# A change to a kernel

A Trainium2 kernel in raw Bass. Each change is traced through the code before it is run; then its result is given, and at the end why.

## The inputs

From the reference program:

~~~python
D_MODEL = 1024
BATCH = 1
SEQ = 512
DEPTH = 2
HEAD_DIM = 64
GROUP_HEADS = 4
GROUP_WIDTH = GROUP_HEADS * HEAD_DIM
N_MIXERS = 4
MIX_WIDTH = N_MIXERS * GROUP_WIDTH
DIFF_HALF = HEAD_DIM // 2
MLSTM_CHUNK = 64
MLSTM_CONV = 4
HGRN_KEY = 64
HGRN_CHUNK = 16
NSA_KV_DIM = HEAD_DIM
CMP_LEN = 32
CMP_STRIDE = 16
SEL_BLOCK = 64
SEL_TOPK = 16
WINDOW = 512
Q_BLOCK = 128
N_GROUPS = 4
EXPERTS_PER_GROUP = 8
TOPK_IN_GROUP = 2
D_EXPERT = 256
EPS = 1e-6
NEG_INF = -1e30
LB_FLOOR = 1e-30
F32 = jnp.float32
IN_WIDTHS = (
    GROUP_WIDTH, GROUP_WIDTH, GROUP_WIDTH,
    GROUP_WIDTH, GROUP_WIDTH, GROUP_WIDTH, GROUP_HEADS, GROUP_HEADS, GROUP_WIDTH,
    GROUP_HEADS * HGRN_KEY, GROUP_HEADS * HGRN_KEY, GROUP_WIDTH, GROUP_WIDTH,
    GROUP_WIDTH, 6 * NSA_KV_DIM, 3 * GROUP_HEADS,
)
IN_COLS = sum(IN_WIDTHS)
kernel_name = "hymba_style_diffattn_mlstm_hgrn2_nsa_hmoe"
~~~

The reference program's inputs, by name, type and shape:

~~~text
x: float32 [1, 512, 1024]
norm_mix: float32 [2, 1024]
norm_ffn: float32 [2, 1024]
w_in: float32 [2, 1024, 3476]
w_out: float32 [2, 1024, 1024]
diff_q_gain: float32 [2, 32]
diff_k_gain: float32 [2, 32]
diff_lambda: float32 [2, 4, 32]
diff_sub_gain: float32 [2, 4, 64]
mlstm_conv: float32 [2, 4, 512]
mlstm_gate_bias: float32 [2, 2, 4]
mlstm_out_gain: float32 [2, 4, 64]
hgrn_lower_bounds: float32 [2, 256]
hgrn_out_gain: float32 [2, 4, 64]
nsa_cmp_pos: float32 [2, 2, 32, 64]
nsa_cmp_w1: float32 [2, 2, 2048, 64]
nsa_cmp_w2: float32 [2, 2, 64, 64]
nsa_q_gain: float32 [2, 64]
nsa_k_gain: float32 [2, 3, 64]
nsa_out_gain: float32 [2, 4, 64]
moe_w_group: float32 [2, 1024, 4]
moe_b_group: float32 [2, 4]
moe_w_expert: float32 [2, 1024, 32]
moe_b_expert: float32 [2, 32]
moe_w_gate: float32 [2, 4, 8, 1024, 256]
moe_w_up: float32 [2, 4, 8, 1024, 256]
moe_w_down: float32 [2, 4, 8, 256, 1024]
~~~

## The kernel

This version passes the check below. Parts that the changes do not touch are left out, as marked.

~~~python
import math
from contextlib import ExitStack
import numpy as np
import concourse.bass as bass
from concourse import mybir
F32 = mybir.dt.float32
I32 = mybir.dt.int32
ALU = mybir.AluOpType
ACT = mybir.ActivationFunctionType
AX = mybir.AxisListType
LAYERS, SEQ, DIM = 2, 512, 1024
P = 128
NC = SEQ // P
KD = DIM // P
HEADS, HD = 4, 64
GW = HEADS * HD
HALF = HD // 2
IN_COLS = 3476
EPS = 1e-6
NEG = -1e30
CMP_LEN, CMP_STRIDE = 32, 16
NCMP = (SEQ - CMP_LEN) // CMP_STRIDE + 1
EXPERTS, GROUPS, PER_GROUP, FF = 32, 4, 8, 256
HB = 32
NB = SEQ // HB
LEVELS = 5
LN_SPLIT = 2.0 ** 50
AQ, AK, AV, BV, BI, BF, BO, CI, CG, DQ, KS, VS, KW, VW, DG, PW = (
    0, 256, 512, 768, 1024, 1028, 1032, 1288, 1544, 1800, 2056, 2120, 2184, 2248, 2312, 2324)
W_IN = [(0, 512), (2824, 384), (3208, 268), (512, 256), (768, 512), (1800, 512), (1280, 260), (1540, 260),
        (2312, 512)]
PROJ = [
# ... lines 33 to 42 left out
LOADS = len(W_IN) + 2
R_DQ, R_DK, R_NQ, R_NK, R_OG, R_BG, R_BE, R_LAM, RW = 0, 32, 64, 128, 320, 1344, 1348, 1380, 1508
C_NM, C_NF, C_CONV, C_POS, C_LB, C_GB, CW = 0, 8, 16, 32, 64, 68, 70
K_ID, K_LVL, K_CAUS, K_CMPB, K_CMPV, K_SEG, K_IOTA, KW_ALL = (
    0, 128, 896, 1024, 1520, 1644, 2156, 2164)
MAPS = []
# ... lines 49 to 54 left out
ITERS = [(m, c) for m in range(len(MAPS)) for c in range(NC)]
ST = 1200
MOE_UNROLL = 2
MOE_TILES = 12 * MOE_UNROLL
MOE_TURNS = EXPERTS // MOE_UNROLL
WOFF = [0, 512, 896, 1152]
ROOTS = 5
# ... lines 62 to 71 left out
def psum_plan():
    at, n = {}, 0
    def add(key):
        nonlocal n
        at[key] = n
        n += 1
    for l in range(LAYERS):
# ... lines 79 to 100 left out
        for kind, i in attention_order():
# ... lines 102 to 129 left out
        at[(l, "moe")] = n
        n += MOE_TILES * MOE_TURNS
    return at
class Steps:
    def __init__(self, eng, own):
        self.eng, self.own, self.n = eng, own, {}
    def count(self, ins, sem):
        ins.then_inc(sem, 1)
        self.n[id(sem)] = self.n.get(id(sem), 0) + 1
        return self.n[id(sem)]
    def then(self, ins, sem=None):
        sem = self.own if sem is None else sem
        self.eng.wait_ge(sem, self.count(ins, sem))
def build(nc, d, out):
    ctx = ExitStack()
    with ctx:
        def sb(name, shape, dt=F32):
            return ctx.enter_context(nc.sbuf_tensor(name, shape, dt))
        def sem(name):
            return ctx.enter_context(nc.semaphore(name))
        X = sb("X", [P, NC, DIM])
        hT = sb("hT", [P, KD, SEQ])
        K = sb("K", [P, KW_ALL])
        R = sb("R", [P, RW])
        C = sb("C", [P, CW])
        M = sb("area", [P, 39008])
        st = sb("stats", [P, ST])
        def area(a, shape):
            n = int(np.prod(shape))
            v = M[:, a:a + n]
            if len(shape) == 2:
                v = v.rearrange("p (a b) -> p a b", a=shape[0])
            if len(shape) == 3:
                v = v.rearrange("p (a b c) -> p a b c", a=shape[0], b=shape[1])
            return v
        tok = area(0, [NC, DIM])
        Pn = area(4096, [NC, PW])
        wring = area(13392, [2, KD, 512])
        bias = area(21584, [8, 512])
        QKT = area(25680, [8, SEQ])
# ... lines 170 to 181 left out
        WT = area(25680, [2, 1280])
        D = area(28240, [2, SEQ])
        E = area(35932, [2, SEQ])
# ... lines 185 to 191 left out
        A = area(31836, [HEADS, SEQ])
        St = area(21584, [2, 16, P])
        ering = area(0, [2, 6144])
        h2n = area(24576, [NC, DIM])
        actT = area(28672, [2, 2, SEQ])
        sil = area(30720, [2, SEQ])
        wr = area(31744, [KD, 36])
        rt = area(32100, [NC, 36])
        ident = K[:, K_ID:K_ID + P]
        caus = K[:, K_CAUS:K_CAUS + P]
        psum = [ctx.enter_context(nc.psum_tensor(f"bank{i}", [P, 512], F32)) for i in range(8)]
        at = psum_plan()
        at_st = [0]
        def small(*shape):
            n = int(np.prod(shape))
            v = st[:, at_st[0]:at_st[0] + n]
            at_st[0] += n
            if len(shape) == 2:
                v = v.rearrange("p (a b) -> p a b", a=shape[0])
            if len(shape) == 3:
                v = v.rearrange("p (a b c) -> p a b c", a=shape[0], b=shape[1])
            return v
# ... lines 214 to 223 left out
        rbest, rsecond, rmark, gprob, rx1 = (small(NC) for _ in range(5))
        ghot, rx0 = small(NC, GROUPS), small(NC, GROUPS)
        hot1, hot2, l8 = (small(NC, PER_GROUP) for _ in range(3))
        rx = (rx0, rx1)
        gate = small(NC, GROUPS, PER_GROUP)
        assert at_st[0] <= ST
        names = """h2_ready const_in x_in par_in w1_in bias_in wr_in out_done
# ... lines 231 to 234 left out
        full = [sem(f"bank_full{i}") for i in range(8)]
        free = [sem(f"bank_free{i}") for i in range(8)]
        w_in_sem = [sem(f"w_in{i}") for i in range(2)]
        e_in = [sem(f"expert_in{i}") for i in range(MOE_UNROLL)]
        def take(eng, key):
            n = at[key]
            if n >= 8:
                eng.wait_ge(free[n % 8], n // 8)
            return psum[n % 8]
        def filled(ins, key):
            ins.then_inc(full[at[key] % 8], 1)
        def ready(eng, key):
            n = at[key]
            eng.wait_ge(full[n % 8], n // 8 + 1)
            return psum[n % 8]
        def release(ins, key):
            ins.then_inc(free[at[key] % 8], 1)
        def copied(eng, key):
            n = at[key]
            eng.wait_ge(free[n % 8], n // 8 + 1)
        def experts_done(eng, l):
            n = at[(l, "moe")] + MOE_TILES - 1
            eng.wait_ge(free[n % 8], n // 8 + 1 + MOE_TILES // 8 * (MOE_TURNS - 1))
        def x_ready(eng, l):
            if l:
                experts_done(eng, l - 1)
            else:
                eng.wait_ge(s["x_in"], 16)
        PTILES = []
        for g, parts in enumerate(PROJ):
            for kind, a, n, what in parts:
                for c in range(NC if kind == "n" else 1):
                    PTILES.append((g, kind, a, n, what, c, what == "kv" or len(PTILES) % 2 == 1))
        def ptile(l, g, kind, what, c):
            return (l, "pn", g, c) if kind == "n" else (l, "pt", what)
        LAST_OF = {g: ptile(0, *[(t[0], t[1], t[4], t[5]) for t in PTILES if t[0] == g][-1])[1:]
# ... lines 271 to 275 left out
        block = ctx.enter_context(nc.Block())
        @block.sync
        def _(sp):
            sp.dma_start(X[:, :, :], d["x"].rearrange("(c p) n -> p c n", p=P)).then_inc(s["x_in"], 16)
            sp.dma_start(K[:, :], d["constants"]).then_inc(s["const_in"], 16)
            def load_expert(l, e, u):
                for n, name in enumerate(("moe_w_gate", "moe_w_up")):
                    sp.dma_start(ering[:, u, 2048 * n:2048 * n + 2048].rearrange("p (k f) -> p k f", k=KD),
                                 d[name][l, bass.ds(e, 1)].rearrange("e (k p) f -> p (e k) f", p=P)) \
                        .then_inc(e_in[u], 16)
                sp.dma_start(ering[:, u, 4096:6144].rearrange("p (k f) -> p k f", k=2),
                             d["moe_w_down"][l, bass.ds(e, 1)].rearrange("e (k p) f -> p (e k) f", p=P)) \
                    .then_inc(e_in[u], 16)
            for l in range(LAYERS):
                if l:
                    experts_done(sp, l - 1)
                sp.dma_start(R[:, :], d["rows"][l:l + 1, :].to_broadcast([P, RW])).then_inc(s["par_in"], 16)
                sp.dma_start(C[:, :], d["columns"][l]).then_inc(s["par_in"], 16)
                for n in range(LOADS):
                    j = l * LOADS + n
                    if n >= 2:
                        ready(sp, (l,) + LAST_OF[n - 2])
                    if n < len(W_IN):
                        a, w = W_IN[n]
                        src = d["w_in"][l, :, a:a + w].rearrange("(k p) n -> p k n", p=P)
                    else:
                        w = 512
                        a = 512 * (n - len(W_IN))
                        src = d["w_out"][l, :, a:a + w].rearrange("(k p) n -> p k n", p=P)
                    sp.dma_start(wring[:, j % 2, :, 0:w], src).then_inc(w_in_sem[j % 2], 16)
                    if n == 1:
                        for i in range(2):
                            sp.dma_start(w1[:, i], d["nsa_cmp_w1"][l, i].rearrange("(j p) m -> p j m", p=P)) \
                                .then_inc(s["w1_in"], 16)
                        sp.dma_start(w2[0:HD, :, :], d["nsa_cmp_w2"][l].rearrange("j k m -> k j m")) \
                            .then_inc(s["w1_in"], 16)
                        sp.dma_start(bias[:, :, :], d["alibi"].rearrange("p (n m) -> p n m", n=8)) \
                            .then_inc(s["bias_in"], 16)
                copied(sp, (l, "wo", NC - 1, 1))
                sp.dma_start(wr[:, :, 0:GROUPS], d["moe_w_group"][l].rearrange("(k p) n -> p k n", p=P)) \
                    .then_inc(s["wr_in"], 16)
                sp.dma_start(wr[:, :, GROUPS:], d["moe_w_expert"][l].rearrange("(k p) n -> p k n", p=P)) \
                    .then_inc(s["wr_in"], 16)
                base = at[(l, "moe")]
                for u in range(MOE_UNROLL):
                    load_expert(l, u, u)
                with sp.Fori(0, MOE_TURNS - 1) as turn:
                    for u in range(MOE_UNROLL):
                        n = base + 12 * u + 11
                        sp.wait_ge(full[n % 8], turn * (MOE_TILES // 8) + n // 8 + 1)
                        load_expert(l, turn * MOE_UNROLL + MOE_UNROLL + u, u)
            experts_done(sp, LAYERS - 1)
            sp.dma_start(out.rearrange("(c p) n -> p c n", p=P), X[:, :, :]).then_inc(s["out_done"], 16)
            sp.wait_ge(s["out_done"], 16)
        @block.tensor
        def _(pe):
            def to_channels(l, name, src):
                for k in range(KD):
                    t = take(pe, (l, name, k))
# ... lines 335 to 337 left out
            def loaded(j):
                pe.wait_ge(w_in_sem[j % 2], 16 * (j // 2 + 1))
# ... lines 340 to 496 left out
            def experts(l):
                base = at[(l, "moe")]
                per = MOE_TILES // 8
                with pe.Fori(0, MOE_TURNS) as turn:
                    for u in range(MOE_UNROLL):
                        w = ering[:, u, :]
                        pe.wait_ge(e_in[u], turn * 48 + 48 * (l * MOE_TURNS + 1))
                        for j in range(4):
                            n = base + 12 * u + j
                            pe.wait_ge(free[n % 8], turn * per + n // 8)
                            t = psum[n % 8]
                            fh, gu = j // 2, j % 2
                            for k in range(KD):
                                a = 2048 * gu + FF * k + P * fh
                                last = pe.matmul(t[:, :], w[:, a:a + P], hT[:, k, :],
                                                 start=(k == 0), stop=(k == KD - 1))
                            last.then_inc(full[n % 8], 1)
                        for j in (1, 3):
                            n = base + 12 * u + j
                            pe.wait_ge(free[n % 8], turn * per + n // 8 + 1)
                        for j in range(8):
                            n = base + 12 * u + 4 + j
                            pe.wait_ge(free[n % 8], turn * per + n // 8)
                            t = psum[n % 8]
                            c, dh = j // 2, j % 2
                            for k in range(2):
                                last = pe.matmul(t[:, :], actT[:, u, k, c * P:(c + 1) * P],
                                                 w[:, 4096 + 1024 * k + 512 * dh:4096 + 1024 * k + 512 * dh + 512],
                                                 start=(k == 0), stop=(k == 1))
                            last.then_inc(full[n % 8], 1)
            pe.wait_ge(s["const_in"], 16)
            for l in range(LAYERS):
                pe.wait_ge(s["h_ready"], l + 1)
# ... lines 530 to 559 left out
                for k in range(KD):
                    copied(pe, (l, "h2", k))
                pe.wait_ge(s["wr_in"], 32 * (l + 1))
                t = take(pe, (l, "rt"))
                for c in range(NC):
# ... lines 565 to 568 left out
                experts(l)
        @block.scalar
        def _(act):
# ... lines 572 to 575 left out
            def root(l, u, a):
                act.wait_ge(s["mean"], ROOTS * l + u + 1)
                act.activation(a, a, ACT.Sqrt).then_inc(s["root"], 1)
            def evens(l, name, col):
                for k in range(0, KD, 2):
                    t = ready(act, (l, name, k))
# ... lines 582 to 586 left out
            act.wait_ge(s["const_in"], 16)
            for l in range(LAYERS):
                x_ready(act, l)
                squares(l, tok)
                root(l, 0, ms[:, 0:NC])
                act.wait_ge(s["par_in"], 32 * (l + 1))
                evens(l, "ht", C_NM)
                for g, kind, a, n, what, c, vector in PTILES:
# ... lines 595 to 682 left out
                base = at[(l, "moe")]
                per = MOE_TILES // 8
                with act.Fori(0, MOE_TURNS) as turn:
                    for u in range(MOE_UNROLL):
                        for fh in range(2):
                            n = base + 12 * u + 2 * fh
                            p = n + 1 - 12
                            act.wait_ge(free[p % 8], turn * per + p // 8 + 1)
                            act.wait_ge(full[n % 8], turn * per + n // 8 + 1)
                            act.activation(sil[:, fh, :], psum[n % 8][:, :], ACT.Silu).then_inc(free[n % 8], 1)
        @block.vector
        def _(dve):
# ... lines 695 to 714 left out
            def mul(o, a, c):
                return dve.tensor_tensor(o, a, c, ALU.mult)
# ... lines 717 to 1013 left out
            def route(l):
                t = ready(dve, (l, "rt"))
                release(dve.tensor_tensor(rt[:, :, :], t[:, 0:36 * NC].rearrange("p (c n) -> p c n", c=NC),
                                          R[:, R_BG:R_BG + 36].rearrange("p (o n) -> p o n", o=1)
                                          .to_broadcast([P, NC, 36]), ALU.add), (l, "rt"))
                copied(dve, (l, "rt"))
                desc = K[:, K_IOTA:K_IOTA + PER_GROUP].rearrange("p (o n) -> p o n", o=1)
                def col(v, n):
                    return v.rearrange("p (c o) -> p c o", o=1).to_broadcast([P, NC, n])
                def first_best(v, n, best, hot):
                    then(dve.tensor_reduce(best, v, AX.X, ALU.max))
                    then(dve.tensor_tensor(hot, v, col(best, n), ALU.is_equal))
                    then(mul(hot, hot, desc[:, :, PER_GROUP - n:].to_broadcast([P, NC, n])))
                    then(dve.tensor_reduce(rmark, hot, AX.X, ALU.max))
                    then(dve.tensor_tensor(hot, hot, col(rmark, n), ALU.is_equal))
                first_best(rt[:, :, 0:GROUPS], GROUPS, rbest, ghot)
                dve.tensor_tensor(rx[0], rt[:, :, 0:GROUPS], col(rbest, GROUPS), ALU.subtract).then_inc(s["rt_x"], 1)
                dve.wait_ge(s["rt_e"], 2 * l + 1)
                then(dve.tensor_reduce(gprob, rx[0], AX.X, ALU.add))
                then(dve.reciprocal(gprob, gprob))
                gh4 = ghot.rearrange("p c (g o) -> p c g o", o=1).to_broadcast([P, NC, GROUPS, PER_GROUP])
                then(mul(gate[:, :, :, :], rt[:, :, GROUPS:].rearrange("p c (g e) -> p c g e", g=GROUPS), gh4))
                then(dve.tensor_reduce(l8, gate[:, :, :, :].rearrange("p c g e -> p c e g"), AX.X, ALU.add))
                first_best(l8, PER_GROUP, rbest, hot1)
                then(dve.scalar_tensor_tensor(l8, hot1, -3e38, l8, ALU.mult, ALU.add))
                first_best(l8, PER_GROUP, rsecond, hot2)
                dve.tensor_tensor(rx[1], rsecond, rbest, ALU.subtract).then_inc(s["rt_x"], 1)
                dve.wait_ge(s["rt_e"], 2 * l + 2)
                then(dve.tensor_scalar(rbest, rx[1], 1.0, None, ALU.add))
                then(dve.reciprocal(rbest, rbest))
                then(mul(gprob, gprob, rbest))
                then(mul(rx[1], rx[1], gprob))
                then(mul(hot1, hot1, col(gprob, PER_GROUP)))
                then(mul(hot2, hot2, col(rx[1], PER_GROUP)))
                then(dve.tensor_tensor(hot1, hot1, hot2, ALU.add))
                h4 = hot1.rearrange("p c (o e) -> p c o e", o=1).to_broadcast([P, NC, GROUPS, PER_GROUP])
                then(mul(gate[:, :, :, :], h4, gh4))
            def experts(l):
                base = at[(l, "moe")]
                per = MOE_TILES // 8
                G = gate[:, :, :, :].rearrange("p c g e -> p c (g e)")
                with dve.Fori(0, MOE_TURNS) as turn:
                    for u in range(MOE_UNROLL):
                        for fh in range(2):
                            n = base + 12 * u + 2 * fh
                            dve.wait_ge(free[n % 8], turn * per + n // 8 + 1)
                            dve.wait_ge(full[(n + 1) % 8], turn * per + (n + 1) // 8 + 1)
                            mul(actT[:, u, fh, :], sil[:, fh, :], psum[(n + 1) % 8][:, :]) \
                                .then_inc(free[(n + 1) % 8], 1)
                        for j in range(8):
                            n = base + 12 * u + 4 + j
                            c, dh = j // 2, j % 2
                            dve.wait_ge(full[n % 8], turn * per + n // 8 + 1)
                            x = X[:, c, 512 * dh:512 * dh + 512]
                            dve.scalar_tensor_tensor(x, psum[n % 8][:, :],
                                                     G[:, c, bass.ds(turn * MOE_UNROLL + u, 1)], x,
                                                     ALU.mult, ALU.add).then_inc(free[n % 8], 1)
            dve.wait_ge(s["const_in"], 16)
            for l in range(LAYERS):
                x_ready(dve, l)
                normalise(l, 0, tok, s["h_ready"])
                dve.wait_ge(s["par_in"], 32 * (l + 1))
                odds(l, "ht", C_NM)
                for g, kind, a, n, what, c, vector in PTILES:
# ... lines 1078 to 1111 left out
_NAMED = ["x", "w_in", "w_out", "nsa_cmp_w1", "nsa_cmp_w2", "moe_w_group", "moe_w_expert",
          "moe_w_gate", "moe_w_up", "moe_w_down"]
def _constants():
# ... lines 1115 to 1118 left out
    s_, t_ = p[:, None], p[None, :]
# ... lines 1120 to 1126 left out
    tokens = P * np.arange(NC)[None, :, None] + p[:, None, None]
# ... lines 1128 to 1135 left out
    d = (p[:, None] + (SEQ - P) - np.arange(SEQ)[None, :]).astype(np.float32)
# ... lines 1137 to 1151 left out
def kernel(**inputs):
# ... lines 1153 to 1162 left out
    d = {n: nc.dram_tensor(n, a.shape, mybir.dt.from_np(a.dtype), kind="ExternalInput").ap()
         for n, a in arrays.items()}
    out = nc.dram_tensor("out", (SEQ, DIM), F32, kind="ExternalOutput").ap()
# ... lines 1166 to 1169 left out
~~~

## The check

Each version is built for the chip and then run in the instruction-level simulator with its race detector on. The run must end, and the outputs must be finite and agree with the reference within bounds. A version can fail by a data race, a semaphore race, a deadlock, NaN or inf, wrong values, a read of memory that it has not written, or a refusal by the build. The simulator fills memory that was never written with NaN and refuses most reads of bytes that still belong to an earlier tile.

## Change 1, to the kernel above

~~~diff
--- before.py
+++ after.py
@@ -43,8 +43,10 @@
 LOADS = len(W_IN) + 2
 R_DQ, R_DK, R_NQ, R_NK, R_OG, R_BG, R_BE, R_LAM, RW = 0, 32, 64, 128, 320, 1344, 1348, 1380, 1508
 C_NM, C_NF, C_CONV, C_POS, C_LB, C_GB, CW = 0, 8, 16, 32, 64, 68, 70
-K_ID, K_LVL, K_CAUS, K_CMPB, K_CMPV, K_SEG, K_IOTA, KW_ALL = (
-    0, 128, 896, 1024, 1520, 1644, 2156, 2164)
+K_ID, K_LVL, K_CAUS, K_CMPB, K_CMPV, K_SEG, K_IOTA = (
+    0, 128, 896, 1024, 1520, 1644, 2156)
+K_SLOT, K_BLK, K_THR, K_UP, K_FOLD, K_T2, K_T4, K_HALF, K_OOB, KW_ALL = (
+    2164, 2292, 2344, 2352, 2480, 2544, 2552, 2560, 2561, 2562)
 MAPS = []
 for _h in range(HEADS):
     for _c in range(2):
@@ -53,10 +55,12 @@
     for _c in range(2):
         MAPS.append((4 + _h // 2, 6 + _c, 64 * (_h % 2), HD, (VS, VW)[_c], HEADS + _h, 12 + _h))
 ITERS = [(m, c) for m in range(len(MAPS)) for c in range(NC)]
-ST = 1200
-MOE_UNROLL = 2
-MOE_TILES = 12 * MOE_UNROLL
-MOE_TURNS = EXPERTS // MOE_UNROLL
+ST = 1560
+SLOTS = 64
+BLOCKS = 48
+TABW = BLOCKS + 4
+OUTSIDE = 8192
+PEEL = 4
 WOFF = [0, 512, 896, 1152]
 ROOTS = 5
 def attention_order():
@@ -127,8 +131,8 @@
         for k in range(KD):
             add((l, "h2", k))
         add((l, "rt"))
-        at[(l, "moe")] = n
-        n += MOE_TILES * MOE_TURNS
+        add((l, "rk"))
+        add((l, "rb"))
     return at
 class Steps:
     def __init__(self, eng, own):
@@ -191,14 +195,35 @@
         kn = area(30800, [2, NC, P])
         A = area(31836, [HEADS, SEQ])
         St = area(21584, [2, 16, P])
-        ering = area(0, [2, 6144])
-        h2n = area(24576, [NC, DIM])
-        actT = area(28672, [2, 2, SEQ])
-        sil = area(30720, [2, SEQ])
-        wr = area(31744, [KD, 36])
-        rt = area(32100, [NC, 36])
+        wgu = area(0, [2, KD, 2 * FF])
+        wdn = area(8192, [2, 2, DIM])
+        h2n = area(13392, [NC, DIM])
+        gi = area(21584, [TABW]).bitcast(I32)
+        si = area(21636, [TABW]).bitcast(I32)
+        ebt = area(21688, [TABW])[0:1, :].bitcast(I32)
+        hots = area(21744, [NC, 2 * EXPERTS])
+        hots8 = area(21744, [2 * NC, EXPERTS])
+        rk = area(22000, [NC + 1, EXPERTS])
+        nblk = area(22160, [EXPERTS])
+        bend = area(22192, [EXPERTS])
+        bst = area(22224, [EXPERTS])
+        selsum = area(22256, [NC, EXPERTS])
+        oslot = area(22384, [2 * NC, P])
+        oblk = area(23408, [2 * NC, 3, TABW])
+        tab = area(24656, [3, TABW])
+        rtmp = area(25680, [BLOCKS * EXPERTS])
+        yc = area(25680, [NC, 2 * DIM])
+        wr = area(33872, [KD, 36])
+        rt = area(34160, [NC, 36])
+        hg = area(34304, [2, 512])
+        hgT = area(35328, [2, 4, P])
+        au = area(36352, [2, 512])
+        ysb = area(37376, [2, 512])
+        sil = area(38400, [2, P])
+        actT = area(38656, [2, P])
         ident = K[:, K_ID:K_ID + P]
         caus = K[:, K_CAUS:K_CAUS + P]
+        index = sb("index", [P, 2, 2], I32)
         psum = [ctx.enter_context(nc.psum_tensor(f"bank{i}", [P, 512], F32)) for i in range(8)]
         at = psum_plan()
         at_st = [0]
@@ -226,16 +251,24 @@
         hot1, hot2, l8 = (small(NC, PER_GROUP) for _ in range(3))
         rx = (rx0, rx1)
         gate = small(NC, GROUPS, PER_GROUP)
+        rank, blk, quot = (small(2 * NC) for _ in range(3))
+        ebf = small(TABW)
+        oblk8 = small(2 * NC, EXPERTS)
         assert at_st[0] <= ST
-        names = """h2_ready const_in x_in par_in w1_in bias_in wr_in out_done
+        names = """h2_ready h2_out sel_ready ob_ready route_ready x_new const_in x_in par_in w1_in bias_in wr_in out_done
             act_own dve_own ss mean root h_ready kvs qkn_ready ck_n cs_x cs_e cs_p gsig exp_done
             lam_d lam_e conv_m silu_m gate_a gate_b gate_r en_d vm_ready md me w_ready
             lb_a lb_b hsig hF hln hx he hqk hst hq_in sq ysq y_ready rt_x rt_e""".split()
         s = {n: sem(n) for n in names}
         full = [sem(f"bank_full{i}") for i in range(8)]
         free = [sem(f"bank_free{i}") for i in range(8)]
+        yc_in = [sem(f"yc_in{c}") for c in range(NC)]
         w_in_sem = [sem(f"w_in{i}") for i in range(2)]
-        e_in = [sem(f"expert_in{i}") for i in range(MOE_UNROLL)]
+        moe = [{n: sem(f"{n}_{l}") for n in """tr_full tr_copied au_full au_copied fold_full silu_done act_ready
+            y_full y_copied gather0 gather1 scatter0 scatter1 gu_in0 gu_in1 dn_in0 dn_in1 gather_index scatter_index""".split()}
+               for l in range(LAYERS)]
+        h_rows = nc.dram_tensor("h_rows", (2 * SEQ, 512), F32, kind="Internal").ap()
+        y_rows = nc.dram_tensor("y_rows", (4 * SEQ, 512), F32, kind="Internal").ap()
         def take(eng, key):
             n = at[key]
             if n >= 8:
@@ -252,14 +285,22 @@
         def copied(eng, key):
             n = at[key]
             eng.wait_ge(free[n % 8], n // 8 + 1)
-        def experts_done(eng, l):
-            n = at[(l, "moe")] + MOE_TILES - 1
-            eng.wait_ge(free[n % 8], n // 8 + 1 + MOE_TILES // 8 * (MOE_TURNS - 1))
         def x_ready(eng, l):
             if l:
-                experts_done(eng, l - 1)
+                eng.wait_ge(s["x_new"], l)
             else:
                 eng.wait_ge(s["x_in"], 16)
+        def pairs(eng, l):
+            eng.wait_ge(s["route_ready"], l + 1)
+            return eng.value_load(ebt[0:1, BLOCKS:BLOCKS + 1], min_val=7, max_val=BLOCKS // 2 - 1)
+        def gathered(e, u):
+            return 16 * (e // 2 + 1) if isinstance(e, int) else e * 8 + (16 - 8 * u)
+        def blocks(eng, last_pair, step):
+            for e in range(PEEL):
+                step(e, e % 2)
+            with eng.Fori(PEEL // 2, last_pair + 1) as turn:
+                for u in range(2):
+                    step(turn * 2 + u, u)
         PTILES = []
         for g, parts in enumerate(PROJ):
             for kind, a, n, what in parts:
@@ -278,31 +319,52 @@
         def _(sp):
             sp.dma_start(X[:, :, :], d["x"].rearrange("(c p) n -> p c n", p=P)).then_inc(s["x_in"], 16)
             sp.dma_start(K[:, :], d["constants"]).then_inc(s["const_in"], 16)
-            def load_expert(l, e, u):
-                for n, name in enumerate(("moe_w_gate", "moe_w_up")):
-                    sp.dma_start(ering[:, u, 2048 * n:2048 * n + 2048].rearrange("p (k f) -> p k f", k=KD),
-                                 d[name][l, bass.ds(e, 1)].rearrange("e (k p) f -> p (e k) f", p=P)) \
-                        .then_inc(e_in[u], 16)
-                sp.dma_start(ering[:, u, 4096:6144].rearrange("p (k f) -> p k f", k=2),
-                             d["moe_w_down"][l, bass.ds(e, 1)].rearrange("e (k p) f -> p (e k) f", p=P)) \
-                    .then_inc(e_in[u], 16)
+            def load_in(l, n):
+                j = l * LOADS + n
+                if n >= 2:
+                    ready(sp, (l,) + LAST_OF[n - 2])
+                if n < len(W_IN):
+                    a, w = W_IN[n]
+                    src = d["w_in"][l, :, a:a + w].rearrange("(k p) n -> p k n", p=P)
+                else:
+                    w = 512
+                    a = 512 * (n - len(W_IN))
+                    src = d["w_out"][l, :, a:a + w].rearrange("(k p) n -> p k n", p=P)
+                sp.dma_start(wring[:, j % 2, :, 0:w], src).then_inc(w_in_sem[j % 2], 16)
+            def load_experts(l):
+                m = moe[l]
+                last_pair = pairs(sp, l)
+                def step(e, u):
+                    x = sp.value_load(ebt[0:1, bass.ds(e, 1)], min_val=0, max_val=EXPERTS - 1)
+                    if not isinstance(e, int) or e >= 2:
+                        sp.wait_ge(m["au_full"], e - 1)
+                    for i, name in enumerate(("moe_w_gate", "moe_w_up")):
+                        sp.dma_start(wgu[:, u, :, FF * i:FF * (i + 1)],
+                                     d[name][l, bass.ds(x, 1)].rearrange("e (k p) f -> p (e k) f", p=P)) \
+                            .then_inc(m[f"gu_in{u}"], 16)
+                    if not isinstance(e, int) or e >= 2:
+                        sp.wait_ge(m["y_full"], e - 1)
+                    sp.dma_start(wdn[:, u, :, :],
+                                 d["moe_w_down"][l, bass.ds(x, 1)].rearrange("e (k p) f -> p (e k) f", p=P)) \
+                        .then_inc(m[f"dn_in{u}"], 16)
+                blocks(sp, last_pair, step)
+                if l + 1 < LAYERS:
+                    for i in range(2):
+                        load_in(l + 1, i)
+                for u in range(2):
+                    sp.wait_ge(m[f"scatter{u}"], last_pair * 16 + 16)
+                sp.wait_ge(m["y_full"], last_pair * 2 + 2)
+                for c in range(NC):
+                    sp.dma_start(yc[:, c, :], y_rows[4 * P * c:4 * P * (c + 1), :]
+                                 .rearrange("(p j) n -> p (j n)", j=4)).then_inc(yc_in[c], 16)
             for l in range(LAYERS):
                 if l:
-                    experts_done(sp, l - 1)
+                    sp.wait_ge(s["x_new"], l)
                 sp.dma_start(R[:, :], d["rows"][l:l + 1, :].to_broadcast([P, RW])).then_inc(s["par_in"], 16)
                 sp.dma_start(C[:, :], d["columns"][l]).then_inc(s["par_in"], 16)
                 for n in range(LOADS):
-                    j = l * LOADS + n
-                    if n >= 2:
-                        ready(sp, (l,) + LAST_OF[n - 2])
-                    if n < len(W_IN):
-                        a, w = W_IN[n]
-                        src = d["w_in"][l, :, a:a + w].rearrange("(k p) n -> p k n", p=P)
-                    else:
-                        w = 512
-                        a = 512 * (n - len(W_IN))
-                        src = d["w_out"][l, :, a:a + w].rearrange("(k p) n -> p k n", p=P)
-                    sp.dma_start(wring[:, j % 2, :, 0:w], src).then_inc(w_in_sem[j % 2], 16)
+                    if l == 0 or n >= 2:
+                        load_in(l, n)
                     if n == 1:
                         for i in range(2):
                             sp.dma_start(w1[:, i], d["nsa_cmp_w1"][l, i].rearrange("(j p) m -> p j m", p=P)) \
@@ -316,15 +378,11 @@
                     .then_inc(s["wr_in"], 16)
                 sp.dma_start(wr[:, :, GROUPS:], d["moe_w_expert"][l].rearrange("(k p) n -> p k n", p=P)) \
                     .then_inc(s["wr_in"], 16)
-                base = at[(l, "moe")]
-                for u in range(MOE_UNROLL):
-                    load_expert(l, u, u)
-                with sp.Fori(0, MOE_TURNS - 1) as turn:
-                    for u in range(MOE_UNROLL):
-                        n = base + 12 * u + 11
-                        sp.wait_ge(full[n % 8], turn * (MOE_TILES // 8) + n // 8 + 1)
-                        load_expert(l, turn * MOE_UNROLL + MOE_UNROLL + u, u)
-            experts_done(sp, LAYERS - 1)
+                sp.wait_ge(s["h2_ready"], l + 1)
+                sp.dma_start(h_rows.rearrange("(c p t) n -> p c (t n)", p=P, t=2), h2n[:, :, :]) \
+                    .then_inc(s["h2_out"], 16)
+                load_experts(l)
+            sp.wait_ge(s["x_new"], LAYERS)
             sp.dma_start(out.rearrange("(c p) n -> p c n", p=P), X[:, :, :]).then_inc(s["out_done"], 16)
             sp.wait_ge(s["out_done"], 16)
         @block.tensor
@@ -494,36 +552,81 @@
                                                  St[64 * o:64 * o + HD, hp, i, 64 * o:64 * o + HD],
                                                  start=False, stop=True, tile_position=(64 * o, j * HB))
                         filled(last, (l, "ho", c, o))
+            def route(l):
+                t = take(pe, (l, "rk"))
+                pe.wait_ge(s["sel_ready"], l + 1)
+                one = K[:, K_IOTA + PER_GROUP - 1:K_IOTA + PER_GROUP].to_broadcast([P, P])
+                for c in range(NC + 1):
+                    before = min(c, NC)
+                    for i in range(before):
+                        last = pe.matmul(t[:, EXPERTS * c:EXPERTS * (c + 1)], one, selsum[:, i, :],
+                                         start=(i == 0), stop=(c == NC and i == NC - 1))
+                    if c < NC:
+                        last = pe.matmul(t[:, EXPERTS * c:EXPERTS * (c + 1)], K[:, K_UP:K_UP + P], selsum[:, c, :],
+                                         start=(c == 0), stop=True)
+                filled(last, (l, "rk"))
+                t = take(pe, (l, "rb"))
+                pe.wait_ge(s["ob_ready"], l + 1)
+                for i in range(2 * NC):
+                    last = pe.matmul(t[:, 0:3 * TABW], oslot[:, i, :],
+                                     oblk[:, i, :, :].rearrange("p a b -> p (a b)"),
+                                     start=(i == 0), stop=(i == 2 * NC - 1))
+                filled(last, (l, "rb"))
             def experts(l):
-                base = at[(l, "moe")]
-                per = MOE_TILES // 8
-                with pe.Fori(0, MOE_TURNS) as turn:
-                    for u in range(MOE_UNROLL):
-                        w = ering[:, u, :]
-                        pe.wait_ge(e_in[u], turn * 48 + 48 * (l * MOE_TURNS + 1))
-                        for j in range(4):
-                            n = base + 12 * u + j
-                            pe.wait_ge(free[n % 8], turn * per + n // 8)
-                            t = psum[n % 8]
-                            fh, gu = j // 2, j % 2
-                            for k in range(KD):
-                                a = 2048 * gu + FF * k + P * fh
-                                last = pe.matmul(t[:, :], w[:, a:a + P], hT[:, k, :],
-                                                 start=(k == 0), stop=(k == KD - 1))
-                            last.then_inc(full[n % 8], 1)
-                        for j in (1, 3):
-                            n = base + 12 * u + j
-                            pe.wait_ge(free[n % 8], turn * per + n // 8 + 1)
-                        for j in range(8):
-                            n = base + 12 * u + 4 + j
-                            pe.wait_ge(free[n % 8], turn * per + n // 8)
-                            t = psum[n % 8]
-                            c, dh = j // 2, j % 2
-                            for k in range(2):
-                                last = pe.matmul(t[:, :], actT[:, u, k, c * P:(c + 1) * P],
-                                                 w[:, 4096 + 1024 * k + 512 * dh:4096 + 1024 * k + 512 * dh + 512],
-                                                 start=(k == 0), stop=(k == 1))
-                            last.then_inc(full[n % 8], 1)
+                m = moe[l]
+                last_pair = pairs(pe, l)
+                for i in range(8):
+                    last = max(v for v in at.values() if v % 8 == i and v <= at[(l, "rb")])
+                    pe.wait_ge(free[i], last // 8 + 1)
+                def turn_tokens(e, u):
+                    half = e // 2 if isinstance(e, int) else None
+                    pe.wait_ge(m[f"gather{u}"], gathered(e, u))
+                    if not isinstance(e, int) or e >= 2:
+                        pe.wait_ge(m["tr_copied"], e - 1)
+                    for k in range(4):
+                        last = pe.transpose(psum[u][:, k * P:(k + 1) * P], hg[:, u, k * P:(k + 1) * P], ident)
+                    last.then_inc(m["tr_full"], 1)
+                def down(e, u):
+                    static = isinstance(e, int)
+                    pe.wait_ge(m["act_ready"], e + 1)
+                    pe.wait_ge(m[f"dn_in{u}"], gathered(e, u))
+                    if not static or e >= 2:
+                        pe.wait_ge(m["y_copied"], e - 1)
+                    for k in range(2):
+                        for j in range(2):
+                            last = pe.matmul(psum[6 + u][SLOTS * j:SLOTS * (j + 1), :],
+                                             actT[:, u, SLOTS * k:SLOTS * (k + 1)],
+                                             wdn[:, u, k, 512 * j:512 * (j + 1)], start=(k == 0), stop=(k == 1),
+                                             tile_position=(0, SLOTS * j))
+                    last.then_inc(m["y_full"], 1)
+                def step(e, u):
+                    static = isinstance(e, int)
+                    pe.wait_ge(m["tr_copied"], e + 1)
+                    pe.wait_ge(m[f"gu_in{u}"], gathered(e, u) * 2)
+                    if not static or e >= 2:
+                        pe.wait_ge(m["au_copied"], e - 1)
+                    for k in range(4):
+                        for j in range(2):
+                            last = pe.matmul(psum[2 + u][SLOTS * j:SLOTS * (j + 1), :],
+                                             hgT[:, u, k, SLOTS * j:SLOTS * (j + 1)], wgu[:, u, 4 * j + k, :],
+                                             start=(k == 0), stop=(k == 3), tile_position=(0, SLOTS * j))
+                    last.then_inc(m["au_full"], 1)
+                    turn_tokens(e + 1, 1 - u)
+                    if not static or e >= 1:
+                        down(e - 1, 1 - u)
+                    pe.wait_ge(m["au_copied"], e + 1)
+                    if not static or e >= 2:
+                        pe.wait_ge(m["act_ready"], e - 1)
+                    for k in range(4):
+                        last = pe.matmul(psum[4 + u][:, SLOTS * k:SLOTS * (k + 1)], au[:, u, k * P:(k + 1) * P],
+                                         K[:, K_FOLD:K_FOLD + SLOTS], start=True, stop=True)
+                    last.then_inc(m["fold_full"], 1)
+                turn_tokens(0, 0)
+                blocks(pe, last_pair, step)
+                pe.wait_ge(m["gather1"], last_pair * 16 + 32)
+                pe.wait_ge(m["gather_index"], last_pair * 2 + 5)
+                pe.wait_ge(m["scatter_index"], last_pair * 2 + 3)
+                down(last_pair * 2 + 1, 1)
             pe.wait_ge(s["const_in"], 16)
             for l in range(LAYERS):
                 pe.wait_ge(s["h_ready"], l + 1)
@@ -566,7 +669,42 @@
                         last = pe.matmul(t[:, 36 * c:36 * c + 36], hT[:, k, c * P:(c + 1) * P], wr[:, k, :],
                                          start=(k == 0), stop=(k == KD - 1))
                 filled(last, (l, "rt"))
+                route(l)
                 experts(l)
+        @block.gpsimd
+        def _(pool):
+            last_h_row, last_y_row = pool.to_reg(2 * SEQ - 1), pool.to_reg(4 * SEQ - 1)
+            for l in range(LAYERS):
+                m = moe[l]
+                last_pair = pairs(pool, l)
+                pool.wait_ge(s["h2_out"], 16 * (l + 1))
+                def next_column(table, i, e, u, done, filled):
+                    if not isinstance(e, int) or e >= 1:
+                        pool.wait_ge(m[f"{done}{1 - u}"], gathered(e - 1, 1 - u))
+                    pool.wait_ge(m[filled], e + 1)
+                    pool.tensor_copy(index[:, i, 1 - u:2 - u], table[:, bass.ds(e + 1, 1)]).then_inc(m[filled], 1)
+                def gather(e, u):
+                    if not isinstance(e, int) or e >= 2:
+                        pool.wait_ge(m["tr_full"], e - 1)
+                    next_column(gi, 0, e, u, "gather", "gather_index")
+                    pool.indirect_dma_start(
+                        out=hg[:, u, :], out_offset=None, in_=h_rows,
+                        in_offset=bass.IndirectOffsetOnAxis(ap=index[:, 0, u:u + 1], axis=0),
+                        bounds_check=last_h_row, oob_is_err=False).then_inc(m[f"gather{u}"], 16)
+                def step(e, u):
+                    gather(e + 2, u)
+                    pool.wait_ge(m["y_copied"], e + 1)
+                    next_column(si, 1, e, u, "scatter", "scatter_index")
+                    pool.indirect_dma_start(
+                        out=y_rows, out_offset=bass.IndirectOffsetOnAxis(ap=index[:, 1, u:u + 1], axis=0),
+                        in_=ysb[:, u, :], in_offset=None,
+                        bounds_check=last_y_row, oob_is_err=False).then_inc(m[f"scatter{u}"], 16)
+                for i, table in enumerate((gi, si)):
+                    pool.tensor_copy(index[:, i, 0:1], table[:, 0:1]) \
+                        .then_inc(m[("gather_index", "scatter_index")[i]], 1)
+                for e in range(2):
+                    gather(e, e)
+                blocks(pool, last_pair, step)
         @block.scalar
         def _(act):
             sc = Steps(act, s["act_own"])
@@ -584,6 +722,28 @@
                     else:
                         ins = act.activation(hT[:, k, :], t[:, :], ACT.Copy, scale=C[:, col + k:col + k + 1])
                     release(ins, (l, name, k))
+            def experts(l):
+                m = moe[l]
+                last_pair = pairs(act, l)
+                def outputs(e, u):
+                    act.wait_ge(m["y_full"], e + 1)
+                    if not isinstance(e, int) or e >= 2:
+                        act.wait_ge(m[f"scatter{u}"], gathered(e - 2, u))
+                    act.activation(ysb[:, u, :], psum[6 + u][:, :], ACT.Copy).then_inc(m["y_copied"], 1)
+                def step(e, u):
+                    static = isinstance(e, int)
+                    act.wait_ge(m["au_full"], e + 1)
+                    if not static or e >= 2:
+                        act.wait_ge(m["fold_full"], e - 1)
+                    act.activation(au[:, u, :], psum[2 + u][:, :], ACT.Copy).then_inc(m["au_copied"], 1)
+                    if not static or e >= 1:
+                        outputs(e - 1, 1 - u)
+                    act.wait_ge(m["fold_full"], e + 1)
+                    if not static or e >= 2:
+                        act.wait_ge(m["act_ready"], e - 1)
+                    act.activation(sil[:, u, :], psum[4 + u][:, 0:P], ACT.Silu).then_inc(m["silu_done"], 1)
+                blocks(act, last_pair, step)
+                outputs(last_pair * 2 + 1, 1)
             act.wait_ge(s["const_in"], 16)
             for l in range(LAYERS):
                 x_ready(act, l)
@@ -680,16 +840,7 @@
                     act.wait_ge(s["rt_x"], 2 * l + i + 1)
                     a = rx[i]
                     act.activation(a, a, ACT.Exp).then_inc(s["rt_e"], 1)
-                base = at[(l, "moe")]
-                per = MOE_TILES // 8
-                with act.Fori(0, MOE_TURNS) as turn:
-                    for u in range(MOE_UNROLL):
-                        for fh in range(2):
-                            n = base + 12 * u + 2 * fh
-                            p = n + 1 - 12
-                            act.wait_ge(free[p % 8], turn * per + p // 8 + 1)
-                            act.wait_ge(full[n % 8], turn * per + n // 8 + 1)
-                            act.activation(sil[:, fh, :], psum[n % 8][:, :], ACT.Silu).then_inc(free[n % 8], 1)
+                experts(l)
         @block.vector
         def _(dve):
             sv = Steps(dve, s["dve_own"])
@@ -1043,31 +1194,95 @@
                 then(dve.reciprocal(rbest, rbest))
                 then(mul(gprob, gprob, rbest))
                 then(mul(rx[1], rx[1], gprob))
-                then(mul(hot1, hot1, col(gprob, PER_GROUP)))
-                then(mul(hot2, hot2, col(rx[1], PER_GROUP)))
-                then(dve.tensor_tensor(hot1, hot1, hot2, ALU.add))
-                h4 = hot1.rearrange("p c (o e) -> p c o e", o=1).to_broadcast([P, NC, GROUPS, PER_GROUP])
-                then(mul(gate[:, :, :, :], h4, gh4))
+                for i, hot in enumerate((hot1, hot2)):
+                    last = mul(hots[:, :, EXPERTS * i:EXPERTS * (i + 1)].rearrange("p c (g e) -> p c g e", g=GROUPS),
+                               hot.rearrange("p c (o e) -> p c o e", o=1).to_broadcast([P, NC, GROUPS, PER_GROUP]),
+                               gh4)
+                then(last)
+                dve.tensor_tensor(selsum[:, :, :], hots[:, :, 0:EXPERTS], hots[:, :, EXPERTS:], ALU.add) \
+                    .then_inc(s["sel_ready"], 1)
+                t = ready(dve, (l, "rk"))
+                release(dve.tensor_copy(rk[:, :, :].rearrange("p a b -> p (a b)"), t[:, 0:(NC + 1) * EXPERTS]),
+                        (l, "rk"))
+                copied(dve, (l, "rk"))
+                thr = K[:, K_THR:K_THR + 8].rearrange("p (o n) -> p o n", o=1)
+                def up(v, n):
+                    return v.rearrange("p (a o) -> p a o", o=1).to_broadcast([v.shape[0], v.shape[1], n])
+                cmp = rtmp[:, 0:8 * EXPERTS].rearrange("p (a b) -> p a b", b=8)
+                then(dve.tensor_tensor(cmp, up(rk[:, NC, :], 8), thr.to_broadcast([P, EXPERTS, 8]), ALU.is_gt))
+                then(dve.tensor_reduce(nblk, cmp, AX.X, ALU.add))
+                then(dve.tensor_tensor_scan(bend, K[:, K_IOTA + PER_GROUP - 1:K_IOTA + PER_GROUP]
+                                            .to_broadcast([P, EXPERTS]), nblk, 0.0, ALU.mult, ALU.add))
+                then(dve.tensor_tensor(bst, bend, nblk, ALU.subtract))
+                for i in range(2):
+                    last = mul(oslot[:, i::2, 0:EXPERTS], hots8[:, i::2, :], rk[:, 0:NC, :])
+                mul(oblk8, hots8[:, :, :], bst.rearrange("p (o e) -> p o e", o=1).to_broadcast([P, 2 * NC, EXPERTS]))
+                then(dve.memset(hg[:, :, :], 0.0))
+                dve.tensor_reduce(rank, oslot[:, :, 0:EXPERTS], AX.X, ALU.add)
+                then(dve.tensor_reduce(blk, oblk8, AX.X, ALU.add))
+                c8 = rtmp[:, 0:64].rearrange("p (a b) -> p a b", b=8)
+                then(dve.tensor_tensor(c8, up(rank, 8), thr.to_broadcast([P, 8, 8]), ALU.is_ge))
+                then(dve.tensor_reduce(quot, c8, AX.X, ALU.add))
+                then(dve.tensor_tensor(blk, blk, quot, ALU.add))
+                dve.tensor_scalar(blk, blk, -1.0, None, ALU.add)
+                then(dve.tensor_scalar(quot, quot, -float(SLOTS), float(SLOTS), ALU.mult, ALU.add))
+                then(dve.tensor_tensor(rank, rank, quot, ALU.add))
+                dve.tensor_tensor(oslot[:, :, :], K[:, K_SLOT:K_SLOT + P].rearrange("p (o n) -> p o n", o=1)
+                                  .to_broadcast([P, 8, P]), up(rank, P), ALU.is_equal)
+                then(dve.tensor_tensor(oblk[:, :, 2, :], K[:, K_BLK:K_BLK + TABW].rearrange("p (o n) -> p o n", o=1)
+                                       .to_broadcast([P, 8, TABW]), up(blk, TABW), ALU.is_equal))
+                mul(oblk[:, :, 0, :], oblk[:, :, 2, :], up(K[:, K_T2:K_T2 + 8], TABW))
+                mul(oblk[:, :, 1, :], oblk[:, :, 2, :], up(K[:, K_T4:K_T4 + 8], TABW)).then_inc(s["ob_ready"], 1)
+                eb = rtmp[0:1, :].rearrange("p (b e) -> p b e", e=EXPERTS)
+                be = bend[0:1, :]
+                then(dve.tensor_tensor(eb, be.rearrange("p (o e) -> p o e", o=1).to_broadcast([1, BLOCKS, EXPERTS]),
+                                       up(K[0:1, K_BLK:K_BLK + BLOCKS], EXPERTS), ALU.is_le))
+                then(dve.tensor_reduce(ebf[0:1, 0:BLOCKS], eb, AX.X, ALU.add))
+                then(dve.tensor_scalar(ebf[0:1, 0:BLOCKS], ebf[0:1, 0:BLOCKS], float(EXPERTS - 1), None, ALU.min))
+                then(dve.tensor_tensor(rtmp[0:1, 0:BLOCKS // 2 - 1], be[:, EXPERTS - 1:].to_broadcast([1, BLOCKS // 2 - 1]),
+                                       K[0:1, K_BLK + 2:K_BLK + BLOCKS:2], ALU.is_gt))
+                then(dve.tensor_reduce(ebf[0:1, BLOCKS:BLOCKS + 1], rtmp[0:1, 0:BLOCKS // 2 - 1], AX.X, ALU.add))
+                dve.tensor_copy(ebt[0:1, 0:BLOCKS + 1], ebf[0:1, 0:BLOCKS + 1])
+                t = ready(dve, (l, "rb"))
+                release(dve.tensor_copy(tab[:, :, :].rearrange("p a b -> p (a b)"), t[:, 0:3 * TABW]), (l, "rb"))
+                copied(dve, (l, "rb"))
+                then(dve.tensor_scalar(tab[:, 2, :], tab[:, 2, :], -1.0, 1.0, ALU.mult, ALU.add))
+                then(dve.tensor_scalar(tab[:, 2, :], tab[:, 2, :], K[:, K_OOB:K_OOB + 1],
+                                       K[:, K_HALF:K_HALF + 1], ALU.mult, ALU.add))
+                for i in range(2):
+                    last = dve.tensor_tensor(tab[:, i, :], tab[:, i, :], tab[:, 2, :], ALU.add)
+                then(last)
+                dve.tensor_copy(gi, tab[:, 0, :])
+                dve.tensor_copy(si, tab[:, 1, :]).then_inc(s["route_ready"], 1)
             def experts(l):
-                base = at[(l, "moe")]
-                per = MOE_TILES // 8
-                G = gate[:, :, :, :].rearrange("p c g e -> p c (g e)")
-                with dve.Fori(0, MOE_TURNS) as turn:
-                    for u in range(MOE_UNROLL):
-                        for fh in range(2):
-                            n = base + 12 * u + 2 * fh
-                            dve.wait_ge(free[n % 8], turn * per + n // 8 + 1)
-                            dve.wait_ge(full[(n + 1) % 8], turn * per + (n + 1) // 8 + 1)
-                            mul(actT[:, u, fh, :], sil[:, fh, :], psum[(n + 1) % 8][:, :]) \
-                                .then_inc(free[(n + 1) % 8], 1)
-                        for j in range(8):
-                            n = base + 12 * u + 4 + j
-                            c, dh = j // 2, j % 2
-                            dve.wait_ge(full[n % 8], turn * per + n // 8 + 1)
-                            x = X[:, c, 512 * dh:512 * dh + 512]
-                            dve.scalar_tensor_tensor(x, psum[n % 8][:, :],
-                                                     G[:, c, bass.ds(turn * MOE_UNROLL + u, 1)], x,
-                                                     ALU.mult, ALU.add).then_inc(free[n % 8], 1)
+                m = moe[l]
+                last_pair = pairs(dve, l)
+                gain = C[:, C_NF:C_NF + KD].rearrange("p (j k o) -> p k j o", j=2, o=1) \
+                    .to_broadcast([P, 4, 2, SLOTS])
+                def tokens(e, u):
+                    static = isinstance(e, int)
+                    dve.wait_ge(m["tr_full"], e + 1)
+                    if not static or e >= 2:
+                        dve.wait_ge(m["au_full"], e - 1)
+                    mul(hgT[:, u].rearrange("p k (j n) -> p k j n", j=2),
+                        psum[u][:, :].rearrange("p (k j n) -> p k j n", k=4, j=2), gain) \
+                        .then_inc(m["tr_copied"], 1)
+                def step(e, u):
+                    tokens(e + 1, 1 - u)
+                    dve.wait_ge(m["silu_done"], e + 1)
+                    if not isinstance(e, int) or e >= 2:
+                        dve.wait_ge(m["y_full"], e - 1)
+                    mul(actT[:, u, :], sil[:, u, :], psum[4 + u][:, P:2 * P]).then_inc(m["act_ready"], 1)
+                tokens(0, 0)
+                blocks(dve, last_pair, step)
+                for c in range(NC):
+                    dve.wait_ge(yc_in[c], 16 * (l + 1))
+                    for j, w in enumerate((gprob, rx[1])):
+                        ins = dve.scalar_tensor_tensor(X[:, c, :], yc[:, c, DIM * j:DIM * (j + 1)], w[:, c:c + 1],
+                                                       X[:, c, :], ALU.mult, ALU.add)
+                        if j == 0:
+                            then(ins)
+                ins.then_inc(s["x_new"], 1)
             dve.wait_ge(s["const_in"], 16)
             for l in range(LAYERS):
                 x_ready(dve, l)
@@ -1133,6 +1348,16 @@
     k[:, K_CMPV:K_CMPV + NC * NCMP] = v.reshape(P, -1)
     k[:, K_SEG:K_SEG + SEQ] = np.arange(SEQ) % HB != 0
     k[:, K_IOTA:K_IOTA + PER_GROUP] = np.arange(PER_GROUP, 0, -1)
+    k[:, K_SLOT:K_SLOT + P] = np.arange(P) % SLOTS
+    k[:, K_BLK:K_BLK + TABW] = np.arange(TABW)
+    k[:, K_THR:K_THR + 8] = SLOTS * np.arange(8)
+    k[:, K_UP:K_UP + P] = s_ < t_
+    k[:, K_FOLD:K_FOLD + SLOTS] = s_ % SLOTS == np.arange(SLOTS)[None, :]
+    token = P * (np.arange(2 * NC) // 2)[None, :] + s_
+    k[:, K_T2:K_T2 + 2 * NC] = 2 * token
+    k[:, K_T4:K_T4 + 2 * NC] = 4 * token + 2 * (np.arange(2 * NC) % 2)[None, :]
+    k[:, K_HALF] = p // SLOTS
+    k[:, K_OOB] = OUTSIDE + p
     d = (p[:, None] + (SEQ - P) - np.arange(SEQ)[None, :]).astype(np.float32)
     al = np.stack([np.where(d >= 0, -sl * d, np.float32(NEG)) for sl in np.concatenate([diff, nsa])], 1)
     return k, al.reshape(P, -1).astype(np.float32)
~~~

### Trace

1. Hunks in order.
 - Constants: K grows from 2164 to 2562 columns, ST from 1200 to 1560; SLOTS 64, BLOCKS 48, TABW 52, PEEL 4.
 - `psum_plan`: the "moe" tiles go, "rk" and "rb" come.
 - Area views: `wgu`, `wdn`, `h2n` (moved to 13392), tables at 21584 to 24812, `rtmp`/`yc` at 25680, `wr`, `rt`, `hg`, `hgT`, `au`, `ysb`, `sil`, `actT`; new tensor `index`.
 - Semaphores: `moe` sets per layer, `yc_in`, `h2_out`, `sel_ready`, `ob_ready`, `route_ready`, `x_new`; DRAM `h_rows`, `y_rows`.
 - SP: `load_in`, `load_experts`. PE: `route`, `experts` on banks 0 to 7. New gpsimd block. ACT and DVE `experts`; DVE `route`.
 - `_constants`: new K columns.

2. Space. Columns: X 4096, hT 4096, K 2562, R 1508, C 70, area 39008, stats 1560, scratch 128, index 4, in all 53032, or 212128 bytes. The Trainium skill gives about 208 KiB usable, so about 700 bytes remain. Stats additions are 24+52+256=332; at most 1200 before, so at most 1532, within the assert's 1560. The new area views end at `actT` 38656+256=38912, below 39008.

3. Do area views collide? `hots` ends 22000, `rk` 22160, `selsum` 22384, `oslot` 23408, `oblk` 24656, `tab` 24812. `yc` ends 33872 where `wr` starts; `wr` ends 34160, `rt` 34304, `hg` 35328, `hgT` 36352, `au` 37376, `ysb` 38400. Of the new views only `rtmp` lies under `yc`, and its last use precedes `route_ready`. `h2n` lies under `wring`; it is filled after the w_out results are in X.

4. Routing values. K_UP holds `s_ < t_`, so rk gives the count of earlier tokens per expert; column group c adds earlier chunks through `one` (K_IOTA+7 holds 1). Group c=0 starts with its K_UP matmul; c=1 starts at i=0 and K_UP follows with start=False; c=4 stops at i=3. Groups run one after another in disjoint columns, so a start that clears the bank's bits harms no finished data.
 Counts against 0,64,...,448 give ceil(count/64). `quot` is floor(rank/64)+1, `blk` becomes bst+floor, and rank becomes rank mod 64. At most (1024+63*32)/64, or 47, blocks exist, and at least 16. The even thresholds 2..46 make 23 comparisons, giving ceil(N/2)-1, within 7..23 as `value_load` declares.

5. Tables. `tab[:, 2]` is 1-count: 0 for a filled slot, then K_HALF is added; an empty slot gets 8192+p+half, past both bounds. Gather row is 2*token+half, scatter row 4*token+2*choice+half. `h_rows` is stored as 2*token+t, and `yc` reads four rows per token, so DIM*j selects choice j. Every token has two distinct experts, so all 2048 y rows are written.

6. Are unfilled `hg` rows unwritten? `then(dve.memset(hg[:, :, :], 0.0))` precedes `route_ready`, on which Pool waits. Later empty slots keep old finite tokens, and their scatter index is out of range. Closed.

7. Pool index ring. Initial copy puts column 0 in slot 0, count 1. gather(0) waits 1, copies column 1 to slot 1 (count 2) and issues from slot 0. gather(1) waits gather0>=16 and count 2, then overwrites slot 0. For turn t, u=0, gather(2t+2) waits gather1 >= 8(2t+1)+8=16(t+1), which is the completion of gather 2t+1. Scatter follows the same rule and is thereby serial. The index read is preceded by `pool.wait_ge(m[filled], e + 1)`, which meets the Trainium skill's demand for a wait between Pool work of different Q7 cores. Largest column copied is 47+2+1=50, below 52.

8. Pipeline buffers. `hg` slot u is regathered after tr_full>=e-1; `hgT` rewritten after au_full>=e-1; `au` after fold_full>=e-1; `sil` after act_ready>=e-1; `actT` after y_full>=e-1; `ysb` after scatter e-2; `wgu` after au_full, `wdn` after y_full. Each names block e-2. Banks 0/1 wait tr_copied, 2/3 au_copied, 4/5 act_ready, 6/7 y_copied. In banks 4/5 the Silu read and the multiply could meet on two engines; `dve.wait_ge(m["silu_done"], e + 1)` separates them.

9. Expert arithmetic. hg row slot+64j holds features 512j onward; transposed block k with `gain` "(j k o) -> p k j o" picks feature 512j+128k+p, matching `wgu[:, u, 4 * j + k, :]`. Both column tiles share a bank but own partitions 0-63 and 64-127, different quadrants, so their starts do not clear each other. K_FOLD adds the halves and transposes: k=0,1 gate, k=2,3 up, matching the 0:P and P:2P reads. Down writes half j at rows 64j, as the scatter expects.

10. Can the loops lock? At PE step e, turn_tokens(e+1) needs gather(e+1) from Pool step e-1, reached after y_copied>=e-1, that is outputs(e-2) in ACT step e-1, fed by down(e-2) in PE step e-1: earlier. down(e-1) needs DVE step e-1, whose tokens(e) needs tr_full e+1 from PE step e-1: earlier. ACT step e takes au_full e+1, then outputs(e-1), which PE supplies before its own au_copied wait. For e=0, 1, 2 the guards drop waits on blocks below zero; a middle trip e=10 has the same order. At the last, e=2L+1, DVE's tokens(2L+2) has PE's turn and gather 2L+2.

11. Tail counts. Gathers run 0..2L+3, with one initial copy: gather_index 2L+5, as PE waits. scatter_index is 1+(2L+2)=2L+3. gather1 counts L+2 transfers, 16L+32. These precede the last down; SP waits both scatter counts and y_full 2L+2 before reading `y_rows`. Hence `x_new` is after every Pool read of `gi`, `si` and `h_rows`, which the next layer overwrites.

12. Does SP's early `load_in(l + 1, 0/1)` hit live `h2n`? Loads j=11 and 12 use wring 1 and 0, and h2n is stored to h_rows first. Pool waits h2_out before gathering, and SP reached this point through au_full waits that depend on gathers. Closed. gu_in adds 32 per block, with `gathered(e, u) * 2`; the next pair cannot start until au_full, so no early fill meets a wait.

13. DVE neighbours without a wait: the oslot and oblk8 products precede `then(memset)`, and the engine is FIFO, so the memset's completion follows theirs. ebt and gi copies are followed by si with `route_ready`; FIFO again. The removed gate update had only the old experts loop as reader; the final add uses gprob and rx[1], both finished in `then`.

14. Next layer's banks: `take` numbers no longer count experts. PE waits for all eight free counts before the experts, and for `h_ready` of the next layer afterwards, which DVE raises after `x_new`; ACT's last outputs fed that. normalise, squares and some area views are left out; nothing printed contradicts them.

15. Forecast: no fault follows from the printed lines. The riskiest access is the out-of-range gather run-ahead with its index slot reuse, closed by `pool.wait_ge(m[f"{done}{1 - u}"], gathered(e - 1, 1 - u))` and PE's final gather and index waits. What remains is the narrow SBUF margin and the builder's handling of dynamic bounds.

Verdict before the run: it passes the check (chance of passing: 80 in 100).

### Result

The version deadlocked.

~~~text
DeadlockException: Deadlock detected!
simulate(): machine quiescent with 13 timeline(s) still parked — deadlock:
  Core 0: PL waits for ACT, ACT waits for PE, PE waits for PL.
  The program has branches, so an instruction said to be still to come may never run.
  Core 0: PL is stuck at I-9271 (FusedRegOps, just before kernel.py:685): y_copied_0 (Sem184) is 33 and must be >= 34. ACT I-5687 (Activation, kernel.py:732) would add 1, but comes 1 instruction after I-9291, where ACT is stuck.
  Core 0: ACT is stuck at I-9291 (FusedRegOps, just before kernel.py:732): y_full_0 (Sem183) is 33 and must be >= 34. PE I-2607 (Matmult, kernel.py:597) would add 1, but comes 6 instruc
~~~

## Trying a fix

Pool waits for y_copied_0 at least 34 with 33 present; ACT waits for y_full_0 at least 34, also at 33. PE's own entry is cut. With last_pair L = 16, the last block is 33. In that step Pool runs `gather(e + 2, u)`, then waits for y_copied 34, and only afterwards `next_column(si, ...)` raises scatter_index from 34 to 2L+3 = 35. ACT's `outputs` needs y_full 34 from `down(last_pair * 2 + 1, 1)`. The added line `pe.wait_ge(m["scatter_index"], last_pair * 2 + 3)` holds that down back until 35: a ring. The gather tail waits are reachable. Step 11 placed all these counts before the last down. The last read of `si` must still finish before `bias` overwrites it, so SP, which issues that load, should wait for 35.

~~~diff
--- before.py
+++ after.py
@@ -355,4 +355,5 @@
                     sp.wait_ge(m[f"scatter{u}"], last_pair * 16 + 16)
                 sp.wait_ge(m["y_full"], last_pair * 2 + 2)
+                sp.wait_ge(m["scatter_index"], last_pair * 2 + 3)
                 for c in range(NC):
                     sp.dma_start(yc[:, c, :], y_rows[4 * P * c:4 * P * (c + 1), :]
@@ -626,5 +627,4 @@
                 pe.wait_ge(m["gather1"], last_pair * 16 + 32)
                 pe.wait_ge(m["gather_index"], last_pair * 2 + 5)
-                pe.wait_ge(m["scatter_index"], last_pair * 2 + 3)
                 down(last_pair * 2 + 1, 1)
             pe.wait_ge(s["const_in"], 16)
~~~

PE can issue the last down, ACT copies it, and Pool makes its final index copy and scatter. SP then passes both scatter waits and scatter_index 2L+3 before loading `yc`; `x_new` follows, so the next layer's writes over `si` and slot 0 of `index` stay ordered. No increment of that layer's semaphore comes after the wait. No space changes. The remaining risk is a fault in layer 1 or the final sum that the deadlock hid. Chance of passing: 85 in 100.

The patched version passed the check.

The pass confirms that the cycle is gone and that no second fault stood behind it in this check; the patched version was not run on a chip. The patch cures the fault. SP already waited for the last scatters before loading `yc`; it now also waits for the index copy that Pool makes just before the last scatter. The kept wait for `y_full` adds nothing, since `scatter_index` 2L+3 implies it. No run tested the SP wait alone, so its need is argued, not proven.

## Why change 1 failed

A wait may stand before a piece of work only if no increment that it counts depends on that work. PE's wait for `scatter_index` 2L+3, with L for `last_pair`, stood before the `down` on which the last increment depends. Before the change PE had no stage peeled off after its loop, and no Pool work stood between its tiles and their release. A chip would hang too, since the cycle is in the program's own waits (not run).

The trace in hindsight. Step 11 went wrong. It counted "scatter_index is 1+(2L+2)=2L+3" and noted "These precede the last down", but checked only that the total is reached at some time.

Step 10 tested for locks only inside the loops: "At the last, e=2L+1" looks at `tokens(2L+2)` and stops before the tail. Following Pool's last step through `pool.wait_ge(m["y_copied"], e + 1)` to ACT's closing `outputs(last_pair * 2 + 1, 1)` would have returned to the `down` that PE had not issued.

Step 15 then cited "PE's final gather and index waits" as the protection, when one of them was the fault. The patched version leaves PE's two gather waits in place and gives the other to SP, whose wait for the last scatters already came after that `down`.

To carry over. When a wait is placed before a piece of work, such as a pipeline's peeled last stage, trace the increments it needs back through each engine's waits and check that none depends on that work; a matching total does not show the count can be reached in time.
